# Rescheduling the first adaLN column reduction of each half into the attention unit loop (TensorE and VectorE)

A Trainium2 kernel in raw Bass, reviewed for correctness before it was run.

## The reference

~~~python
import jax, jax.numpy as jnp
from jax import lax
import numpy as np
D_MODEL = 1024
BATCH = 1
SEQ = 512
DEPTH = 2
N_MIXERS = 2
HEAD_DIM = 64
N_HEADS = D_MODEL // HEAD_DIM
DILATED_GROUPS = ((128, 1), (512, 4), (2048, 16))
N_GROUPS = len(DILATED_GROUPS)
ROPE_THETA = 500000.0
ROPE_DIM = HEAD_DIM // 4
BLK = 64
CONV_WIDTH = 3
FFN_HIDDEN = -(-8 * D_MODEL // (3 * 256)) * 256
NORM_EPS = 1e-6
NEG_INF = -1e30
kernel_name = "hybrid_dilated_attn_shortconv_adaln_encoder"
def rms_norm(x, g):
    xf = x.astype(jnp.float32)
    r = lax.rsqrt(jnp.mean(xf * xf, axis=-1, keepdims=True) + NORM_EPS)
    return (xf * r).astype(x.dtype) * g
def modulate(h, shift, scale):
    return h * (1 + scale) + shift
def rope_partial(x, pos):
    half = ROPE_DIM // 2
    inv = ROPE_THETA ** (-jnp.arange(half, dtype=jnp.float32) * (2.0 / ROPE_DIM))
    ang = pos.astype(jnp.float32)[:, None] * inv[None, :]
    cos = jnp.cos(ang)[None, :, None, :]
    sin = jnp.sin(ang)[None, :, None, :]
    xr = x[..., :ROPE_DIM].astype(jnp.float32)
    x1, x2 = xr[..., :half], xr[..., half:]
    rot = jnp.concatenate([x1 * cos - x2 * sin, x2 * cos + x1 * sin], axis=-1).astype(x.dtype)
    return jnp.concatenate([rot, x[..., ROPE_DIM:]], axis=-1)
def banded_window_attention(q, k, v, half_window):
    N, L, H, Dh = q.shape
    nb = -(-L // BLK)
    Lp = nb * BLK
    qb = jnp.pad(q, ((0, 0), (0, Lp - L), (0, 0), (0, 0))).reshape(N, nb, BLK, H, Dh)
    def neighbourhood(t):
        t = jnp.pad(t, ((0, 0), (BLK, Lp - L + BLK), (0, 0), (0, 0))).reshape(N, nb + 2, BLK, H, Dh)
        return jnp.concatenate([t[:, :-2], t[:, 1:-1], t[:, 2:]], axis=2)
    kb, vb = neighbourhood(k), neighbourhood(v)
    qpos = jnp.arange(nb)[:, None] * BLK + jnp.arange(BLK)[None, :]
    kpos = jnp.arange(nb)[:, None] * BLK - BLK + jnp.arange(3 * BLK)[None, :]
    kp = kpos[:, None, :]
    mask = (jnp.abs(qpos[:, :, None] - kp) <= half_window) & (kp >= 0) & (kp < L)
    s = jnp.einsum('nbqhd,nbkhd->nbhqk', qb, kb, preferred_element_type=jnp.float32) * (Dh ** -0.5)
    s = jnp.where(mask[None, :, None], s, NEG_INF)
    m = jnp.max(s, axis=-1, keepdims=True)
    p = jnp.exp(s - m)
    l = jnp.sum(p, axis=-1, keepdims=True)
    o = jnp.einsum('nbhqk,nbkhd->nbqhd', p.astype(v.dtype), vb, preferred_element_type=jnp.float32)
    o = o / jnp.transpose(l, (0, 1, 3, 2, 4))
    lse = jnp.transpose((m + jnp.log(l))[..., 0], (0, 1, 3, 2))
    o = o.reshape(N, Lp, H, Dh)[:, :L]
    lse = lse.reshape(N, Lp, H)[:, :L]
    return o, lse
def dilated_attention(q, k, v, dilation, half_window):
    B, S, H, Dh = q.shape
    L = S // dilation
    def split(t):
        return t.reshape(B, L, dilation, H, Dh).transpose(0, 2, 1, 3, 4).reshape(B * dilation, L, H, Dh)
    o, lse = banded_window_attention(split(q), split(k), split(v), half_window)
    o = o.reshape(B, dilation, L, H, Dh).transpose(0, 2, 1, 3, 4).reshape(B, S, H, Dh)
    lse = lse.reshape(B, dilation, L, H).transpose(0, 2, 1, 3).reshape(B, S, H)
    return o, lse
def dilated_mixture_mixer(h, w_qkv, w_o, pos):
    B, S, _ = h.shape
    qkv = (h @ w_qkv).reshape(B, S, N_GROUPS, 3, N_HEADS, HEAD_DIM)
    outs, lses = [], []
    for g, (window, dil) in enumerate(DILATED_GROUPS):
        q = rope_partial(qkv[:, :, g, 0], pos)
        k = rope_partial(qkv[:, :, g, 1], pos)
        o, lse = dilated_attention(q, k, qkv[:, :, g, 2], dil, window // (2 * dil))
        outs.append(o)
        lses.append(lse)
    wts = jax.nn.softmax(jnp.stack(lses, axis=0), axis=0)
    o = jnp.einsum('gbsh,gbshd->bshd', wts, jnp.stack(outs, axis=0))
    return o.reshape(B, S, D_MODEL).astype(h.dtype) @ w_o
def short_conv_mixer(h, w_in, conv_w, w_out):
    b_gate, c_gate, u = jnp.split(h @ w_in, 3, axis=-1)
    z = lax.conv_general_dilated(
        c_gate * u, conv_w[:, None, :], window_strides=(1,),
        padding=[((CONV_WIDTH - 1) // 2, (CONV_WIDTH - 1) // 2)],
        dimension_numbers=('NWC', 'WIO', 'NWC'), feature_group_count=D_MODEL)
    return (b_gate * z) @ w_out
def swiglu_ffn(h, w_in, w_out):
    g, u = jnp.split(h @ w_in, 2, axis=-1)
    return (jax.nn.silu(g) * u) @ w_out
def setup_inputs(seed: int = 0) -> dict:
    key = jax.random.key(seed)
    ks = jax.random.split(key, 16)
    D, F = D_MODEL, FFN_HIDDEN
    n_a = (DEPTH + N_MIXERS - 1) // N_MIXERS
    n_b = DEPTH // N_MIXERS
    nrm = lambda k, shape, fan: jax.random.normal(k, shape, jnp.float32) * (fan ** -0.5)
    return {
        "x": jax.random.normal(ks[0], (BATCH, SEQ, D), jnp.float32),
        "c": jax.random.normal(ks[1], (BATCH, D), jnp.float32),
        "attn_w_qkv": nrm(ks[2], (n_a, D, N_GROUPS * 3 * D), D),
        "attn_w_o": nrm(ks[3], (n_a, D, D), D),
        "conv_w_in": nrm(ks[4], (n_b, D, 3 * D), D),
        "conv_w": nrm(ks[5], (n_b, CONV_WIDTH, D), CONV_WIDTH),
        "conv_w_out": nrm(ks[6], (n_b, D, D), D),
        "ada_w": nrm(ks[7], (DEPTH, D, 6 * D), D),
        "ada_b": 0.02 * jax.random.normal(ks[8], (DEPTH, 6 * D), jnp.float32),
        "norm_mix_g": 1.0 + 0.02 * jax.random.normal(ks[9], (DEPTH, D), jnp.float32),
        "norm_ffn_g": 1.0 + 0.02 * jax.random.normal(ks[10], (DEPTH, D), jnp.float32),
        "ffn_w_in": nrm(ks[11], (DEPTH, D, 2 * F), D),
        "ffn_w_out": nrm(ks[12], (DEPTH, F, D), F),
        "final_g": 1.0 + 0.02 * jax.random.normal(ks[13], (D,), jnp.float32),
    }
def reference(x, c, attn_w_qkv, attn_w_o, conv_w_in, conv_w, conv_w_out, ada_w, ada_b,
              norm_mix_g, norm_ffn_g, ffn_w_in, ffn_w_out, final_g):
    pos = jnp.arange(x.shape[1], dtype=jnp.int32)
    cond = jax.nn.silu(c)
    for i in range(DEPTH):
        mod = (cond @ ada_w[i] + ada_b[i])[:, None, :]
        sh1, sc1, g1, sh2, sc2, g2 = jnp.split(mod, 6, axis=-1)
        h = modulate(rms_norm(x, norm_mix_g[i]), sh1, sc1)
        j = i // N_MIXERS
        if i % N_MIXERS == 0:
            y = dilated_mixture_mixer(h, attn_w_qkv[j], attn_w_o[j], pos)
        else:
            y = short_conv_mixer(h, conv_w_in[j], conv_w[j], conv_w_out[j])
        x = x + g1 * y
        h = modulate(rms_norm(x, norm_ffn_g[i]), sh2, sc2)
        x = x + g2 * swiglu_ffn(h, ffn_w_in[i], ffn_w_out[i])
    return rms_norm(x, final_g)
_drawn_inputs = setup_inputs
def setup_inputs(seed=0):
    import zlib
    import numpy as np
    out = dict(_drawn_inputs(seed))
    spreads = {}
    factors = {'norm_ffn_g': 2.885, 'norm_mix_g': 3.16, 'final_g': 2.779}
    for name, (base, spread) in spreads.items():
        noise = np.random.default_rng([zlib.crc32(name.encode()), seed]).standard_normal(out[name].shape)
        drawn = base * np.exp(spread * noise) if base else spread * noise
        out[name] = __import__('jax').numpy.asarray(drawn.astype(out[name].dtype))
    for name, factor in factors.items():
        out[name] = (out[name] * factor).astype(out[name].dtype)
    return out
~~~

## The kernel before

This version passed the check below.

Parts that the change does not touch are left out, as marked.

~~~python
from contextlib import ExitStack
import numpy as np
import concourse.bass as bass
from concourse import mybir
F32 = mybir.dt.float32
F32R = mybir.dt.float32r
ALU = mybir.AluOpType
ACT = mybir.ActivationFunctionType
AX_X = mybir.AxisListType.X
P = 128
D = 1024
S = 512
KT = D // P
F = 2816
FT = F // P
FH = FT // 2
DH = 64
GROUPS = 3
CLS = 4
EPS = 1e-6
SCALE = DH ** -0.5
NEG = -1e30
WIN = DH
WSTART = (0, 16, 48, 64)
HEAD_PAIRS = 4
BLOCKS = 8
SLAB = BLOCKS * P
RING = 3
HALF_SLABS = 36
WO0 = 2 * HALF_SLABS
FFN0 = WO0 + KT
FFN_SLABS = 2 * (2 * FH + FH)
CONV_IN = FFN0 + FFN_SLABS
CONV_OUT = CONV_IN + 3 * KT
FFN1 = CONV_OUT + KT
SLABS = FFN1 + FFN_SLABS
AJ = 512
ARING = 4
JOBS_START = 4
JOBS_L0 = 12
JOBS = 24
UNITS = 4 * 2 * CLS
STEPS = 6
LEAD = 12
TILE_UNIT = {(8 * n + 7 - LEAD) // STEPS: divmod(n + 6, 6) for n in range(6 * (HEAD_PAIRS - 1))}
ALONE = 8 * (HEAD_PAIRS - 1)
LAG = 2
FFO_SLAB = tuple((FH * m + FH - 1) // BLOCKS for m in range(KT))
V_BANK = ((0, 1, 2, 3), (4, 5, 0, 1), (2, 3, 4, 5))
CHUNKS_TILE = ((0, 1), (2, 3), (4,), (5,), (6,), (7,))
CHUNKS_UNIT = {2: (0, 1, 2, 3), 6: (4, 5, 6, 7)}
CHUNKS_FFN = tuple(tuple(divmod(c, 8) for c in range(a, b)) for a, b in ((0, 6), (6, 11), (11, 16)))
SETUP = 1 + 2 * 2 * GROUPS
LINKS_PAIR = 24
FFO_BANK = (0, 1, 2, 3, 4, 5, 4, 5)
# ... lines 56 to 58 left out
def encoder(nc, xT, cT, wstream, adaw, adab, gains, convw, masks, rope, ident, outT):
    with ExitStack() as ctx:
# ... lines 61 to 66 left out
        def sem(name):
            return ctx.enter_context(nc.semaphore(name))
# ... lines 69 to 91 left out
        V = sb("v", [P, GROUPS, CLS, S])
# ... lines 93 to 118 left out
        ps = ctx.enter_context(nc.psum_tensor("ps", [P, 8, 512], F32))
        flat = ps[:, :, :].rearrange("p b n -> p (b n)")
        MODB = 7
        SBANK, PTB, OB = 2, 4, 6
        NB = 6
# ... lines 124 to 182 left out
        def _(sp):
# ... lines 184 to 194 left out
            sp.dma_start(gain[:, :], gains).then_inc(small_in, 16)
            for job in range(JOBS_START):
                for k in range(8):
                    load_ada(job, k)
                    if job < 2 and k % 2:
                        t = 4 * job + k // 2
                        sp.dma_start(x[:, t, :], xT[:, t, :]).then_inc(x_in, 16)
                    if job == JOBS_START - 1 and k == 3:
                        load_slab(0, 0)
                if job == 0:
# ... lines 205 to 211 left out
            with sp.Fori(0, 2) as hf:
# ... lines 213 to 215 left out
                with sp.Fori(0, 4) as pr:
                    for c in range(6):
                        load_slab(hf * 12 + pr * 2 + 5, c)
                        for k in {1: (0, 1, 2, 3), 5: (4, 5, 6, 7)}.get(c, ()):
                            load_ada(JOBS_START + hf * 4 + pr, k)
            sp.wait_ge(hid_lo, KT)
            sp.dma_start(x[:, :, :], xT).then_inc(x_in, 16)
# ... lines 223 to 402 left out
        def _(dve):
# ... lines 404 to 414 left out
            def ada_chunk(job, k, par):
                dve.wait_ge(ada_in[k % ARING], job * 32 + 16 * (k // ARING) + 16)
                src = aring[:, k % ARING, :]
                if k == 0:
                    if isinstance(job, int) and 2 <= job < JOBS_START:
                        dve.wait_ge(ada_red, job - 1)
                    nc.vector.tensor_scalar(acc[:, par, :], src, cond[:, 0:1], None, ALU.mult).then_inc(ada_acc, 1)
                else:
                    dve.wait_ge(ada_acc, job * 8 + k)
                    nc.vector.scalar_tensor_tensor(out=acc[:, par, :], in0=src, scalar=cond[:, k:k + 1],
                                                   in1=acc[:, par, :],
                                                   op0=ALU.mult, op1=ALU.add).then_inc(ada_acc, 1)
            def mod_add(job, jobs):
                dve.wait_ge(ada_red, job + jobs)
                c = bass.ds(job * 4, 4 * jobs)
# ... lines 430 to 454 left out
                        nc.vector.scalar_tensor_tensor(out=sq[:, t, :], in0=x[:, t, :],
                                                       scalar=gain[:, KT * i + t:KT * i + t + 1],
                                                       in1=ps[:, NB, :], op0=ALU.mult,
                                                       op1=ALU.mult).then_inc(fin_ready, 1)
                        continue
                    if i * KT + t >= 2:
                        dve.wait_ge(h_ready, i * KT + t - 1)
                    nc.vector.scalar_tensor_tensor(out=xr[:, t % 2, :], in0=x[:, t, :],
                                                   scalar=aff[:, KT * i + t:KT * i + t + 1], in1=ps[:, NB, :],
                                                   op0=ALU.mult, op1=ALU.mult).then_inc(xr_ready, 1)
                    if t:
                        low_h(i, t - 1, vec - KT)
                if vec is not None:
                    low_h(i, KT - 1, vec - KT)
            def low_h(i, t, vec):
                dve.wait_ge(hhi_ready, i * KT + t + 1)
                nc.vector.scalar_tensor_tensor(out=hl[:, t, :], in0=xr[:, t % 2, :], scalar=modv[:, vec + t:vec + t + 1],
                                               in1=hh[:, t, :].bitcast(F32), op0=ALU.add,
                                               op1=ALU.subtract).then_inc(h_ready, 1)
            nc.vector.memset(eps[:, :], EPS)
            nc.vector.memset(ones[:, :], 1.0).then_inc(setup, 1)
            dve.wait_ge(cond_ready, 1)
            for job in range(JOBS_START):
                for k in range(8):
                    ada_chunk(job, k, job % 2)
                    if job == JOBS_START - 1 and k == 5:
                        inverse(0)
            mod_add(0, JOBS_START)
            norm(0, SC1)
            dve.wait_ge(h_ready, KT)
            for e in (0, 1):
                for b in (0, 1):
                    r = slice(DH * (1 - b), DH * (1 - b) + DH)
                    nc.vector.memset(k0l[e, b][r, :].bitcast(F32), 0.0).then_inc(setup, 1)
                    for g in (1, 2):
                        nc.vector.memset(qg[e, g, b][r, :], 0.0).then_inc(setup, 1)
            swap = [(j + 8) % 16 if j < 16 else j for j in range(32)]
            with dve.Fori(0, 2) as hf:
                enter(hf, HEAD_PAIRS * LINKS_PAIR)
                for g in range(GROUPS):
                    for tt in (2, 3):
                        if tt == 2:
                            dve.wait_ge(v_done, hf * 9 + 3 * g + 3)
                        else:
                            dve.wait_ge(slab_done, hf * HALF_SLABS + 4 * g + 4)
                        nc.vector.tensor_copy(V[:, g, tt, :], ps[:, V_BANK[g][tt], :]).then_inc(v_dve, 1)
                def chunks(pr, some):
                    for k in some:
                        ada_chunk(hf * 4 + (JOBS_START + pr), k, pr % 2)
                def rotate(pr, i):
                    g, is_k, e = i // 2, i % 2, pr % 2
                    dve.wait_ge(slab_done, hf * HALF_SLABS + (12 + 6 * pr + i + 1))
                    if i == 1 or i == 2:
                        dve.wait_ge(q0_hi, hf * 24 + (6 * pr + (2 if i == 1 else 6)))
                    if pr == 0 and i == 0:
                        dve.wait_ge(tables_in, 64)
                    nc.vector.tensor_tensor(ropeA[:, :], ps[:, i % 2, :], cosT[:, :],
                                            ALU.mult).then_inc(link_cos, 1)
                    nc.vector.stream_shuffle(ropeB[:, :], ps[:, i % 2, :], swap).then_inc(rope_read, 1)
                    dve.wait_ge(rope_read, hf * 24 + (6 * pr + i + 1))
                    link(nc.vector.tensor_tensor(ropeB[:, :], ropeB[:, :], sinT[:, :], ALU.mult))
                    dve.wait_ge(link_cos, hf * 24 + (6 * pr + i + 1))
                    if g == 0:
                        nc.vector.tensor_tensor(ropeA[:, :], ropeA[:, :], ropeB[:, :],
                                                ALU.add).then_inc(rope_raw, 1)
                        for b in (0, 1):
                            r, o = slice(DH * b, DH * b + DH), slice(DH * (1 - b), DH * (1 - b) + DH)
                            dve.wait_ge(q0_hi, hf * 24 + (6 * pr + 2 * is_k + b + 1))
                            if is_k:
                                link(nc.vector.tensor_tensor(k0l[e, b][r, :], ropeA[r, :],
                                                             k0h[e, b][r, :].bitcast(F32), ALU.subtract))
                            else:
                                link(nc.vector.tensor_tensor(
                                    q0[e, b][o, :].rearrange("p (r m) -> p r m", r=CLS), classes(ropeA[r, :]),
                                    q0[e, b][r, :].bitcast(F32).rearrange("p (r m) -> p r m", r=CLS),
                                    ALU.subtract))
                    elif is_k:
                        ins = nc.vector.tensor_tensor(kg[e, g][:, :].rearrange("p (r m) -> p r m", r=CLS),
                                                      classes(ropeA[:, :]), classes(ropeB[:, :]), ALU.add)
                        if g == 2:
                            ins.then_inc(qk_ready, 1)
                        else:
                            link(ins)
                    else:
                        for b in (0, 1):
                            r = slice(DH * b, DH * b + DH)
                            link(nc.vector.tensor_tensor(
                                qg[e, g, b][r, :].rearrange("p (r m) -> p r m", r=CLS),
                                classes(ropeA[r, :]), classes(ropeB[r, :]), ALU.add))
                def masked(u):
                    dve.wait_ge(s_done, hf * UNITS + (u + 1))
                    nc.vector.memset(turn[:, u % 4:u % 4 + 1], 0.0)
                    nc.vector.tensor_tensor_reduce(
                        Sb[:, u % 3, :], flat[:, s_bank(u) * 512:s_bank(u) * 512 + 768], mask[:, u % 4, :],
                        -SCALE, 3e38, ALU.add, ALU.min, nmax[:, u % 4:u % 4 + 1]).then_inc(s_read, 1)
                def normalise(u):
                    dve.wait_ge(exp_done, hf * UNITS + (u + 1))
                    link(nc.vector.reciprocal(rden[:, u % 4:u % 4 + 1], den[:, u % 4:u % 4 + 1]))
                    nc.vector.tensor_scalar(Sb[:, u % 3, :], Sb[:, u % 3, :], rden[:, u % 4:u % 4 + 1],
                                            None, ALU.mult).then_inc(prob_ready, 1)
                def take_t(u):
                    if u % 4 == 0 and u:
                        dve.wait_ge(pv_done, hf * 8 + u // 4)
                    dve.wait_ge(pt_done, hf * UNITS + (u + 1))
                    nc.vector.tensor_copy(PT12[:, :, u % 4, :],
                                          ps[:, PTB + 1, 0:256].rearrange("p (g n) -> p g n", g=2)
                                          ).then_inc(pt12_ready, 1)
                for i in range(6):
                    chunks(0, CHUNKS_TILE[i])
                    rotate(0, i)
                mod_add(hf * 4 + JOBS_START, 1)
                for u in range(-1, UNITS + LAG):
                    pr = u // 8 + 1
                    if 0 <= u < UNITS:
                        masked(u)
                    if 0 < u <= UNITS:
                        normalise(u - 1)
                    if pr < HEAD_PAIRS:
                        chunks(pr, CHUNKS_UNIT.get(u % 8, ()) if u >= 0 else ())
                    if u in TILE_UNIT:
                        rotate(*TILE_UNIT[u])
                    if u >= LAG:
                        take_t(u - LAG)
                    if u >= 0 and u % 8 == 7 and pr < HEAD_PAIRS:
                        mod_add(hf * 4 + (JOBS_START + pr), 1)
                leave(2)
            for t in range(KT):
                dve.wait_ge(hid_hi, t + 1)
                nc.vector.tensor_tensor(hl[:, t, :], x[:, t, :], hh[:, t, :].bitcast(F32),
                                        ALU.subtract).then_inc(hid_lo, 1)
            def residual(src, gvec, m):
                nc.vector.scalar_tensor_tensor(out=x[:, m, :], in0=src, scalar=modv[:, gvec + m:gvec + m + 1],
                                               in1=x[:, m, :], op0=ALU.mult, op1=ALU.add).then_inc(x_upd, 1)
            for m in range(KT):
                dve.wait_ge(slab_done, WO0 + m + 1)
                if m == 0:
                    dve.wait_ge(x_in, 16 * (KT + 1))
                residual(ps[:, m % 2, :], G1, m)
                if m:
                    add_square(1, m - 1)
            def ffn(i, base, layer, upd):
                norm(i, layer * L1 + SC2)
                for half in range(2):
                    n0 = base + half * 3 * FH
                    g0 = (HID_F1 if layer else HID_F0) + half * FH
                    gates = (2 * layer + half) * FH
                    def hidden(slabs, cnt, t, dst):
                        dve.wait_ge(slab_done, slabs)
                        dve.wait_ge(gate_ready, dst + (gates + 1))
                        gt = gate[:, t % 3, :]
                        link(nc.vector.tensor_tensor(gt, gt, ps[:, 2 * (t % 3) + 1, :], ALU.mult))
                        hi = hidh[:, bass.ds(dst, 1), :].rearrange("p a n -> p (a n)")
                        lo = hidl[:, bass.ds(dst, 1), :].rearrange("p a n -> p (a n)")
                        nc.vector.tensor_copy(hi, gt).then_inc(hid_hi, 1)
                        dve.wait_ge(hid_hi, cnt + 1)
                        nc.vector.tensor_tensor(lo, gt, hi.bitcast(F32), ALU.subtract).then_inc(hid_lo, 1)
                    with dve.Fori(0, 3) as it:
                        enter(it, 3 + (layer == 0))
                        job = it * 2 + (JOBS_L0 + half * 6)
                        for t in range(3):
                            if layer == 0:
                                for jj, k in CHUNKS_FFN[t]:
                                    ada_chunk(job + jj, k, jj)
                            hidden(it * 6 + (n0 + 2 * t + 2), it * 3 + (g0 + t), t, it * 3 + t)
                        if layer == 0:
                            mod_add(job, 2)
                        leave(3)
                    for t in range(9, FH):
                        hidden(n0 + 2 * t + 2, g0 + t, t, t)
                    for m in range(KT):
                        if m < KT - 1:
                            dve.wait_ge(ffo_done, (2 * layer + half) * (KT - 1) + m + 1)
                        else:
                            dve.wait_ge(slab_done, n0 + 3 * FH)
                        if half:
                            dve.wait_ge(x_upd, upd + m + 1)
                        residual(ps[:, FFO_BANK[m], :], layer * L1 + G2, m)
                        if half and m:
                            add_square(i + 1, m - 1)
            ffn(1, FFN0, 0, U_WO)
            norm(2, L1 + SC1)
            link(nc.vector.memset(cu[:, :], 0.0))
            with dve.Fori(0, KT // 2) as it:
                enter(it, 2 * 4)
                for t in range(2):
                    m = it * 2 + t
                    dve.wait_ge(slab_done, it * 6 + (CONV_IN + 3 * t + 3))
                    dve.wait_ge(cpy_ready, m + 1)
                    link(nc.vector.tensor_tensor(cu[:, 1:S + 1], cbuf[:, t, :], ps[:, 3 * t + 2, :], ALU.mult))
                    link(nc.vector.tensor_scalar(zb[:, :], cu[:, 0:S], cw[:, bass.ds(m * 3, 1)], None, ALU.mult))
                    for w in (1, 2):
                        link(nc.vector.scalar_tensor_tensor(out=zb[:, :], in0=cu[:, w:S + w],
                                                            scalar=cw[:, bass.ds(m * 3 + w, 1)], in1=zb[:, :],
                                                            op0=ALU.mult, op1=ALU.add))
                    nc.vector.tensor_tensor(zb[:, :], zb[:, :], ps[:, 3 * t, :], ALU.mult).then_inc(y_raw, 1)
                    dve.wait_ge(y_raw, m + 1)
                    hi = hidh[:, bass.ds(m, 1), :].rearrange("p a n -> p (a n)")
                    lo = hidl[:, bass.ds(m, 1), :].rearrange("p a n -> p (a n)")
                    nc.vector.tensor_copy(hi, zb[:, :]).then_inc(hid_hi, 1)
                    dve.wait_ge(hid_hi, m + (HID_CONV + 1))
                    nc.vector.tensor_tensor(lo, zb[:, :], hi.bitcast(F32), ALU.subtract).then_inc(hid_lo, 1)
                leave(KT // 2)
            for m in range(KT):
                dve.wait_ge(slab_done, CONV_OUT + m + 1)
                residual(ps[:, m % 2, :], L1 + G1, m)
                if m:
                    add_square(3, m - 1)
            ffn(3, FFN1, 1, U_CO)
            norm(4, None)
        @block.tensor
        def _(pe):
            def passes(out, w_hi, w_lo, a_hi, a_lo, first, last):
                nc.tensor.matmul(out, w_hi, a_hi, start=first, stop=False)
                nc.tensor.matmul(out, w_hi, a_lo, start=False, stop=False)
                return nc.tensor.matmul(out, w_lo, a_hi, start=False, stop=last)
            def slab(q, c):
                pe.wait_ge(lo_ready, 3 * q + c + 1)
                return c % RING
            def project(q, c, bank, ah=hh, al=hl, tiles=None):
                s = slab(q, c)
                for k in range(KT):
                    if tiles is not None:
                        pe.wait_ge(tiles[0], tiles[1] + k + 1)
                    last = passes(ps[:, bank, :], wblk(whi, s, k), wblk(wlo, s, k), ah[:, k, :], al[:, k, :],
                                  k == 0, k == KT - 1)
                last.then_inc(slab_done, 1)
            def project_two(q, c, bank, ready):
                for s in range(2):
                    slab(q, c + s)
                for k in range(KT):
                    pe.wait_ge(h_ready, ready + k + 1)
                    for s in range(2):
                        i = (c + s) % RING
                        last = passes(ps[:, bank + s, :], wblk(whi, i, k), wblk(wlo, i, k), hh[:, k, :], hl[:, k, :],
                                      k == 0, k == KT - 1)
                        if k == KT - 1:
                            last.then_inc(slab_done, 1)
            def reduce_ada(job, par):
                pe.wait_ge(ada_acc, job * 8 + 8)
                for c in range(AJ // P):
                    last = nc.tensor.matmul(ps[:, MODB, bass.ds(job * 4 + c, 1)], acc[:, par, c * P:c * P + P],
                                            ones[:, 0:1], start=True, stop=True)
                last.then_inc(ada_red, 1)
            def mean_square(i):
                pe.wait_ge(ssum_ready, i + 1)
                for t in range(CLS):
                    nc.tensor.matmul(ps[:, NB, t:t + 1], ssum[:, t * P:t * P + P], ones[:, 0:1],
                                     start=(t == 0), stop=False)
                pe.wait_ge(sq_ready, KT * (i + 1))
                for t in range(CLS):
                    last = nc.tensor.matmul(ps[:, NB, t:t + 1], sq[:, KT - 1, t * P:t * P + P], ones[:, 0:1],
                                            start=False, stop=(t == CLS - 1))
                last.then_inc(ssq_ready, 1)
                pe.wait_ge(rstd_ready, i + 1)
                for t in range(CLS):
                    last = nc.tensor.matmul(ps[:, NB, t * P:t * P + P], rstd[:, t:t + 1].to_broadcast([P, P]), idn[:, :],
                                            start=(t == 0), stop=(t == CLS - 1))
                last.then_inc(rb_ready, 1)
            def values(hf, n):
                pr, head = divmod(n, 2)
                units = hf * UNITS + (4 * n + 4)
                pe.wait_ge(pt0_ready, units * 2)
                pe.wait_ge(pt12_ready, units)
                if head == 0 and pr:
                    pe.wait_ge(o_ready, hf * 4 + pr)
                rows = slice(DH * head, DH * head + DH)
                cols = slice(pr * P + DH * head, pr * P + DH * head + DH)
                for g in (1, 2):
                    for r in range(CLS):
                        nc.tensor.matmul(ps[rows, OB, r * P:r * P + P], V[:, g, r, cols], PT12[:, g - 1, r, :],
                                         start=(g == 1 and r == 0), stop=False)
                out = ps[rows, OB, :].rearrange("p (r m) -> p r m", r=CLS)
                for t in range(CLS):
                    last = nc.tensor.matmul(out[:, :, WSTART[t]:WSTART[t] + WIN], V[:, 0, t, cols], PT0[:, t, :, :],
                                            start=False, stop=(t == CLS - 1))
                last.then_inc(pv_done, 1)
            pe.wait_ge(setup, 1)
            for job in range(JOBS_START):
                if job == JOBS_START - 1:
                    pe.wait_ge(id_in, 16)
                    mean_square(0)
                reduce_ada(job, job % 2)
            with pe.Fori(0, 2) as hf:
                for g in range(GROUPS):
                    for s in range(4):
                        sl = slab(hf * 12, 4 * g + s)
                        for tt in range(CLS):
                            if s == 0 and (g == 2 or (g == 1 and tt > 1)):
                                copied, n = (v_act, 2 * g + tt - 3) if tt > 1 else (v_dve, tt + 1)
                                pe.wait_ge(copied, hf * 6 + n)
                            for kk in range(2):
                                k = 2 * s + kk
                                if g == 0 and tt == 0:
                                    pe.wait_ge(h_ready, k + 1)
                                tok = slice(tt * P, tt * P + P) if g == 0 else slice(tt, S, CLS)
                                wh = whi[:, sl, kk * 512:kk * 512 + 512]
                                wl = wlo[:, sl, kk * 512:kk * 512 + 512]
                                out = ps[:, V_BANK[g][tt], :]
                                nc.tensor.matmul(out, hh[:, k, tok], wh, start=(k == 0), stop=False)
                                nc.tensor.matmul(out, hh[:, k, tok], wl, start=False, stop=False)
                                last = nc.tensor.matmul(out, hl[:, k, tok], wh, start=False, stop=(k == KT - 1))
                            if s == 3 and tt < 3:
                                last.then_inc(v_done, 1)
                        last.then_inc(slab_done, 1)
                def steps(first, last):
                    for step in range(first, last):
                        tile, k = divmod(step, KT)
                        c, bank = 12 + tile, tile % 2
                        if k == 0:
                            if tile >= 2:
                                pe.wait_ge(rope_read, hf * 24 + (tile - 1))
                            else:
                                pe.wait_ge(v_dve, hf * 6 + 4)
                            slab(hf * 12, c)
                        ins = passes(ps[:, bank, :], wblk(whi, c % RING, k), wblk(wlo, c % RING, k), hh[:, k, :],
                                     hl[:, k, :], k == 0, k == KT - 1)
                        if k == KT - 1:
                            ins.then_inc(slab_done, 1)
                def scores(u):
                    pr, head, r = u // 8, u // 4 % 2, u % 4
                    e = pr % 2
                    if u % 8 == 0:
                        pe.wait_ge(qk_ready, hf * 4 + (pr + 1))
                    if u == 0:
                        pe.wait_ge(v_act, hf * 6 + 6)
                        pe.wait_ge(v_dve, hf * 6 + 6)
                        pe.wait_ge(setup, SETUP)
                    elif u < ALONE:
                        pe.wait_ge(s_read, hf * UNITS + u)
                    elif u > ALONE:
                        pe.wait_ge(s_read, hf * UNITS + u - 1)
                    rs = slice(r * P, r * P + P)
                    bank = s_bank(u)
                    out = ps[:, bank, :]
                    nc.tensor.matmul(out, q0[e, head][:, rs], k0h[e, head][:, :], start=True, stop=False)
                    nc.tensor.matmul(out, q0[e, head][:, rs], k0l[e, head][:, :], start=False, stop=True)
                    for g in (1, 2):
                        last = nc.tensor.matmul(ps[:, bank + 1, (g - 1) * P:g * P], qg[e, g, head][:, rs],
                                                kg[e, g][:, rs], start=True, stop=True)
                    last.then_inc(s_done, 1)
                def transpose(u):
                    n = hf * UNITS + u
                    if u:
                        pe.wait_ge(pt0_ready, hf * (2 * UNITS) + 2 * u)
                        pe.wait_ge(pt12_ready, n)
                    pe.wait_ge(prob_ready, n + 1)
                    for b in range(6):
                        o = PTB * 512 + b * P
                        last = nc.tensor.transpose(flat[:, o:o + P], Sb[:, u % 3, b * P:b * P + P], idn[:, :])
                    last.then_inc(pt_done, 1)
                pair_steps = 6 * KT
                steps(0, pair_steps)
                reduce_ada(hf * 4 + JOBS_START, 0)
                steps(pair_steps, pair_steps + LEAD)
                for u in range(UNITS + LAG):
                    pr = u // 8 + 1
                    if u < UNITS:
                        scores(u)
                    if u % 8 == 7 and pr < HEAD_PAIRS:
                        reduce_ada(hf * 4 + (JOBS_START + pr), pr % 2)
                    step = pair_steps + LEAD + STEPS * u
                    steps(step, min(step + STEPS, HEAD_PAIRS * pair_steps))
                    if u % 4 == LAG and u > 4:
                        values(hf, u // 4 - 1)
                    if u >= LAG:
                        transpose(u - LAG)
                values(hf, 2 * HEAD_PAIRS - 1)
            for m in range(KT):
                if m >= 2:
                    pe.wait_ge(x_upd, m - 1)
                project(WO0 // 3, m, m % 2, tiles=(hid_lo, HID_O) if m == 0 else None)
            def ffn(i, base, layer, upd):
                mean_square(i)
                for half in range(2):
                    n0 = base + half * 3 * FH
                    g0 = (HID_F1 if layer else HID_F0) + half * FH
                    def pair(q, c, t, cnt, ready):
                        pe.wait_ge(hid_lo, cnt)
                        if ready is not None:
                            project_two(q, c, 0, ready)
                            return
                        for s in range(2):
                            project(q, c + s, 2 * (t % 3) + s)
                    if half == 1:
                        pe.wait_ge(x_upd, upd + KT)
                    with pe.Fori(0, 3) as it:
                        for t in range(3):
                            pair(it * 2 + n0 // 3, n0 % 3 + 2 * t, t, it * 3 + (g0 + t - 2),
                                 KT * i if half == 0 and t == 0 else None)
                            if layer == 0 and t:
                                reduce_ada(it * 2 + (JOBS_L0 + half * 6 + t - 1), t - 1)
                    for t in range(9, FH):
                        pair(0, n0 + 2 * t, t, g0 + t - 2, None)
                    for b in range(FH * KT):
                        m, k = divmod(b, FH)
                        n = n0 + 2 * FH + b // BLOCKS
                        if b % BLOCKS == 0:
                            s = slab(0, n)
                        if m == 0:
                            pe.wait_ge(hid_lo, g0 + max(k + 1, FH - 1))
                        if k == 0 and m >= 6:
                            pe.wait_ge(x_upd, upd + KT * half + m - 1)
                        last = passes(ps[:, FFO_BANK[m], :], wblk(whi, s, b % BLOCKS), wblk(wlo, s, b % BLOCKS),
                                      hidh[:, k, :], hidl[:, k, :], k == 0, k == FH - 1)
                        if k == FH - 1 and m < KT - 1:
                            last.then_inc(ffo_done, 1)
                        if b % BLOCKS == BLOCKS - 1:
                            last.then_inc(slab_done, 1)
            ffn(1, FFN0, 0, U_WO)
            mean_square(2)
            with pe.Fori(0, KT // 2) as it:
                for t in range(2):
                    pe.wait_ge(hid_lo, it * 2 + (HID_CONV + t - 1))
                    q, c = it * 2 + CONV_IN // 3, CONV_IN % 3 + 3 * t
                    if t == 0:
                        project_two(q, c, 0, 2 * KT)
                    for s in range(0 if t else 2, 3):
                        project(q, c + s, 3 * t + s)
            for m in range(KT):
                if m == 0:
                    pe.wait_ge(hid_lo, HID_CONV + KT - 1)
                if m >= 2:
                    pe.wait_ge(x_upd, U_F0 + m - 1)
                project(0, CONV_OUT + m, m % 2, hidh, hidl, tiles=(hid_lo, HID_CONV) if m == 0 else None)
            ffn(3, FFN1, 1, U_CO)
            mean_square(4)
def constants():
    m = np.arange(P)[:, None]
    masks = np.full((P, CLS, S + 2 * P), NEG, np.float32)
    for r in range(CLS):
        masks[:, r, :S][np.abs(CLS * m + r - np.arange(S)[None, :]) <= 64] = 0
        masks[:, r, S:S + P][np.abs(m - np.arange(P)[None, :]) <= 64] = 0
        masks[:, r, S + P:][(m - np.arange(P)[None, :]) % 4 == 0] = 0
    half = DH // 8
    inv = np.float32(500000.0) ** (-np.arange(half, dtype=np.float32) * np.float32(2.0 / (DH // 4)))
    ang = (np.arange(S, dtype=np.float32)[None, :] * inv[:, None]).astype(np.float32)
    rope = np.zeros((2, P, S), np.float32)
    rope[0] = 1
    for head in (0, DH):
        for part, sign in ((0, -1), (half, 1)):
            rope[0, head + part:head + part + half] = np.cos(ang)
            rope[1, head + part:head + part + half] = sign * np.sin(ang)
    return masks, rope, np.eye(P, dtype=np.float32)
def blocks(w):
    k, n = w.shape
    return w.reshape(k // P, P, n // P, P).transpose(2, 1, 0, 3).reshape(n // P, P, -1)
def feature_major(v):
    return np.ascontiguousarray(v.reshape(-1, P).T)
def weight_stream(qkv, wo, ffn_in, ffn_out, conv_in, conv_out):
    qkv = qkv.reshape(D, GROUPS, 3, D)
    out = []
    for half in range(2):
        for g in range(GROUPS):
            v = qkv[:, g, 2, half * 512:half * 512 + 512].reshape(4, 2, P, 512)
            out.append(v.transpose(0, 2, 1, 3).reshape(4, P, SLAB))
        for pair in range(4 * half, 4 * half + 4):
            for g in range(GROUPS):
                for which in range(2):
                    out.append(blocks(qkv[:, g, which, pair * P:pair * P + P]))
    out.append(blocks(wo))
    def ffn(w_in, w_out):
        for half in range(2):
            for t in range(half * FH, half * FH + FH):
                for o in (0, F):
                    out.append(blocks(w_in[:, o + t * P:o + t * P + P]))
            b = blocks(w_out[half * FH * P:(half + 1) * FH * P]).reshape(KT, P, FH, P)
            out.append(b.transpose(0, 2, 1, 3).reshape(FH, BLOCKS, P, P).transpose(0, 2, 1, 3).reshape(FH, P, SLAB))
    ffn(ffn_in[0], ffn_out[0])
    for m in range(KT):
# ... lines 924 to 930 left out
def kernel(x, c, attn_w_qkv, attn_w_o, conv_w_in, conv_w, conv_w_out, ada_w, ada_b, norm_mix_g, norm_ffn_g,
# ... lines 932 to 953 left out
    args = [nc.dram_tensor(k, v.shape, mybir.dt.from_np(v.dtype), kind="ExternalInput").ap() for k, v in arrays.items()]
    args.append(nc.dram_tensor("outT", (P, KT, S), F32, kind="ExternalOutput").ap())
# ... lines 956 to 959 left out
~~~

## The change

In each half of the attention phase, the ada job accumulated during the first head pair was reduced on TensorE between two runs of projection steps, and VectorE added its bias before the unit loop began. The change moves both into unit 1, so TensorE goes straight from pair 0's projections into the lead steps and VectorE goes straight from the last rotation of pair 0 into pair 1. The modulation columns are only needed after the attention loop, so finishing them a little later costs nothing. Order and count of the reductions are meant to stay as they were.

~~~diff
--- before.py
+++ after.py
@@ -561,9 +561,8 @@
                                           ).then_inc(pt12_ready, 1)
                 for i in range(6):
                     chunks(0, CHUNKS_TILE[i])
                     rotate(0, i)
-                mod_add(hf * 4 + JOBS_START, 1)
                 for u in range(-1, UNITS + LAG):
                     pr = u // 8 + 1
                     if 0 <= u < UNITS:
                         masked(u)
@@ -574,8 +573,10 @@
                     if u in TILE_UNIT:
                         rotate(*TILE_UNIT[u])
                     if u >= LAG:
                         take_t(u - LAG)
+                    if u == 1:
+                        mod_add(hf * 4 + JOBS_START, 1)
                     if u >= 0 and u % 8 == 7 and pr < HEAD_PAIRS:
                         mod_add(hf * 4 + (JOBS_START + pr), 1)
                 leave(2)
             for t in range(KT):
@@ -803,14 +804,15 @@
                         last = nc.tensor.transpose(flat[:, o:o + P], Sb[:, u % 3, b * P:b * P + P], idn[:, :])
                     last.then_inc(pt_done, 1)
                 pair_steps = 6 * KT
                 steps(0, pair_steps)
-                reduce_ada(hf * 4 + JOBS_START, 0)
                 steps(pair_steps, pair_steps + LEAD)
                 for u in range(UNITS + LAG):
                     pr = u // 8 + 1
                     if u < UNITS:
                         scores(u)
+                    if u == 1:
+                        reduce_ada(hf * 4 + JOBS_START, 0)
                     if u % 8 == 7 and pr < HEAD_PAIRS:
                         reduce_ada(hf * 4 + (JOBS_START + pr), pr % 2)
                     step = pair_steps + LEAD + STEPS * u
                     steps(step, min(step + STEPS, HEAD_PAIRS * pair_steps))
~~~

## The check

The check is the build for the chip, then a run in the instruction-level simulator with its race detector on. The run must end, and the outputs must be finite and agree with the reference within bounds. The ways it can end:

A. it passes
B. a data race: two accesses to the same memory (SBUF, PSUM or DRAM) that nothing orders, a PSUM bank conflict among them
C. a semaphore race: a wait that different increments can meet, or an increment or clear that is not ordered with a wait and can change what the wait sees
D. deadlock or hang: instructions wait on each other for ever, whether the build finds the cycle, the simulator stops, or the run times out
E. NaN or inf turns up in an output or on the way
F. wrong values: finite, but they differ from the reference by more than the check allows
G. a read of memory that was never written or still holds another tile's data, or an access out of bounds
H. the build refuses the kernel: no space, an operand or instruction that the hardware rules do not allow, or a check of the builder such as low-precision accumulation
I. the chip stops the program with an error

## The review, before the run

**Semaphore counts.** `ada_red` still rises in job order. In a half, TensorE reduces job `hf*4+4` at u=1 and the next three at u=7, 15 and 23. VectorE's `mod_add` waits for 5 at u=1 and 6 at u=7 in the first half, and for 9 and 10 in the second. Both `u == 1` tests are met once per trip. Safe.

**Deadlock.** At u=1 VectorE runs `masked(1)`, `normalise(0)`, `rotate(1, 2)`, then `mod_add`. TensorE runs `scores(1)`, the reduction, then steps 66 to 71.
- `scores(1)` needs `s_read` 1, from `masked(0)`.
- The reduction needs `ada_acc` at job*8+8, reached in `chunks(0, ...)`.
- `rotate(1, 2)` needs tile 8, which ends at step 71 and waits for nothing after `mod_add`.

No cycle.

**acc.** Half 0 of `acc` is next written by pair 2's chunk at u=10. That is after `mod_add` at u=1 has waited for the reduction. Half 1, written at u=2, was drained earlier. Safe.

**PSUM.** `MODB` is bank 7. Scores at u=1 should use banks 2 and 3 (the body of `s_bank` is not shown), transposes 4 and 5, values 6, projections 0 and 1. The reduction now falls inside tile 8's accumulation group, but `start=True` in bank 7 clears no bits in bank 0. The u=7 reduction already sits mid-tile. The next write of bank 7 waits for `ada_acc` from chunks at u=2 and 6, after the read. Safe.

**Link count.** Per pair there are 15 from `rotate` and 8 from `normalise`. One from `mod_add` makes `LINKS_PAIR = 24`, so `mod_add` evidently carries a link. The total of 96 per trip is unchanged. No TensorE wait shown uses the link semaphore.

**Values.** `modv` columns 16 to 47 are read only after the loop. Numerics are untouched.

**What the old position also did.** `mod_add` stood between `rotate(0, 5)` and `rotate(1, 0)`, and its link made VectorE wait for its own completion. `rotate(0, 5)` ends with `nc.vector.tensor_tensor(kg[e, g]..., classes(ropeA[:, :]), classes(ropeB[:, :]), ALU.add)`. For g=2 that takes `ins.then_inc(qk_ready, 1)` in place of `link(ins)`. VectorE never waits on `qk_ready`.

`TILE_UNIT` has n=0 at (7-12)//6 = -1, so the loop's first trip, u=-1, calls `rotate(1, 0)`. In that trip `masked`, `normalise`, `chunks` and `take_t` all do nothing. The next VectorE datapath instruction is therefore `tensor_tensor(ropeA[:, :], ps[:, i % 2, :], cosT[:, :], ...)`, followed by a shuffle into `ropeB`. Both overwrite what the `kg[0, 2]` add reads.

The only wait between them is `slab_done` at hf*36+19, the end of tile 6. Tile 6 needed `rope_read` 5, raised by the shuffle of `rotate(0, 4)`. That does not cover the add, so no semaphore orders its read before these writes.

Later pairs are protected. `rotate(1, 5)` is at u=5 and `rotate(2, 0)` at u=7, with linked reciprocals between. The same holds for 13 and 15.

**Does program order suffice?** The Trainium skill's VectorE page says the drain between operations does not make a same-engine read-after-write safe. This case is write-after-read, which an in-order stream would probably survive in value. The kernel nevertheless guards such cases by semaphore. `dve.wait_ge(h_ready, i * KT + t - 1)` protects `xr` from VectorE's own earlier read, and the `kg[e, 1]` add is linked before the next rotation. The remaining doubt is whether the detector accepts program order for a same-engine write-after-read.

**Least trusted place:** the boundary from `rotate(0, 5)` to `rotate(1, 0)`, on `ropeA` and `ropeB`.

Chances: A 0.36, B 0.56, C 0.02, D 0.02, E 0.005, F 0.02, G 0.005, H 0.005, I 0.005.

Forecast: B

## The result

The version failed with a data race.

~~~text
RaceCondition: Single-core race (core 0)
WRITE(rope_a_96) without proper synchronization with prior op READ(rope_a_96) which is DVE instruction #109, but this WRITE is only synchronized with DVE instructions through #108.
Prior Instruction I-2720 : DVE TensorTensor wait:S[link_cos]>=R[DVE_tmp_2639] out=[dt.float32@k2_0_93_set:[[512, 128], [1, 512]]] in=[dt.float32@rope_a_96_set:[[512, 128], [1, 4], [4, 128]], dt.float32@rope_b_97_set:[[512, 128], [1, 4], [4, 128]]] op=AluOpType.add  update:S[qk_ready]++1
Current Instruction I-2724 : DVE TensorTensor wait:S[slab_done]>=R[DVE_tmp_2721] out=[dt.float32@rope_a_96_set:[[512, 128], [1, 512]]] in=[dt.float32@ps_set:[[4096, 128], [1, 512]], dt.float32@cos_68_set:[[512, 128], [1, 512]]] op=AluOpType.mult  update:S[link_cos]++1
~~~

## The repair

A later version passed the same check. Against the failing version:

~~~diff
--- before.py
+++ after.py
@@ -500,18 +500,20 @@
                         nc.vector.tensor_copy(V[:, g, tt, :], ps[:, V_BANK[g][tt], :]).then_inc(v_dve, 1)
                 def chunks(pr, some):
                     for k in some:
                         ada_chunk(hf * 4 + (JOBS_START + pr), k, pr % 2)
                 def rotate(pr, i):
                     g, is_k, e = i // 2, i % 2, pr % 2
                     dve.wait_ge(slab_done, hf * HALF_SLABS + (12 + 6 * pr + i + 1))
                     if i == 1 or i == 2:
                         dve.wait_ge(q0_hi, hf * 24 + (6 * pr + (2 if i == 1 else 6)))
+                    if pr and i == 0:
+                        dve.wait_ge(qk_ready, hf * 4 + pr)
                     if pr == 0 and i == 0:
                         dve.wait_ge(tables_in, 64)
                     nc.vector.tensor_tensor(ropeA[:, :], ps[:, i % 2, :], cosT[:, :],
                                             ALU.mult).then_inc(link_cos, 1)
                     nc.vector.stream_shuffle(ropeB[:, :], ps[:, i % 2, :], swap).then_inc(rope_read, 1)
                     dve.wait_ge(rope_read, hf * 24 + (6 * pr + i + 1))
                     link(nc.vector.tensor_tensor(ropeB[:, :], ropeB[:, :], sinT[:, :], ALU.mult))
                     dve.wait_ge(link_cos, hf * 24 + (6 * pr + i + 1))
                     if g == 0:
~~~

## Why

**The fault.** The change deletes `mod_add(hf * 4 + JOBS_START, 1)` from between the last `rotate(0, i)` and the unit loop. That call was also the only thing there that ordered a read of `ropeA` and `ropeB` before their next write.

**The read.** `rotate(0, 5)` has g = 2 and `is_k` = 1. It ends with the `kg[e, g]` add, which reads `classes(ropeA[:, :])` and `classes(ropeB[:, :])`. For g = 2 the code takes `ins.then_inc(qk_ready, 1)` where g = 1 takes `link(ins)`. No VectorE code shown waits on `qk_ready`.

**The write.** In `TILE_UNIT`, n = 0 gives (7 - 12)//6 = -1 and `divmod(6, 6)` = (1, 0). So the loop's first trip, u = -1, calls `rotate(1, 0)`. In that trip `masked`, `normalise`, `take_t` and `mod_add` are excluded by their conditions, and `chunks` gets an empty tuple. The next VectorE operation is therefore the cosine product, which writes `ropeA`.

**The wait that does not help.** The cosine product waits only for `slab_done` at hf*36 + 19, the end of projection tile 6. That tile waited for `rope_read` at hf*24 + 5, raised by the shuffle of `rotate(0, 4)`. This lies before the add.

**The message.** I-2720 is an add into a `k2_0` buffer that raises `qk_ready`: the `kg[0, 2]` add. I-2724 waits on `slab_done` and writes `rope_a` from `ps` and `cos`: the cosine product. Buffer e = 0 belongs to pairs 0 and 2. For pair 2 the add falls at u = 13 and the next rotation at u = 15, with linked reciprocals between them, so the pair in the message is pair 0. The write is ordered only "through #108", and the read is #109, one instruction short.

That fits the last earlier wait covering the linked sine product, which stands just before the add in `rotate`. It is an inference, since the numbering is not printed.

**Why the old position passed.** The rest of `mod_add` and the body of `link` are left out above. The count `LINKS_PAIR = 24` leaves one link per pair for `mod_add`, after 15 in `rotate` and 8 in `normalise`. A wait for the completion of a later VectorE instruction covers the add too, if the detector counts an engine's instructions as a prefix. The wording "through #108" suggests that it does.

**The repair.** The two added lines are the whole repair:

- `if pr and i == 0:`
- `dve.wait_ge(qk_ready, hf * 4 + pr)`

`qk_ready` rises once per pair, at the end of `rotate(pr, 5)`. Before `rotate(pr, 0)` it has been raised hf*4 + pr times, so the value is exact. The producer is earlier on the same engine, so the wait cannot deadlock.

The wait stands before the cosine product and the shuffle, so it orders the add before the writes of both `ropeA` and `ropeB`. This is a true ordering through the reader's own completion, not a silencing of the check.

For pr = 2 and 3 it repeats an order that linked reciprocals already give: `rotate(1, 5)` is at u = 5 and `rotate(2, 0)` at u = 7, and likewise 13 and 15. The moved `mod_add` and `reduce_ada` stay at u = 1 and the version passes, so the check accepts their new place.

**Not settled.** The message names `ropeA` only. That `ropeB` raced in the same way follows from the code and is not run.

## On a chip

Harm is doubtful and not run on a chip: this is a write-after-read between consecutive VectorE operations, so the later write would have to overtake the earlier operation's reads. The Trainium skill's page "VectorE: DVE Perf Modes" reports stale data for a same-engine read-after-write without a semaphore and gives no measurement for a write-after-read. Nothing shown therefore proves either damage or safety.

## The review in hindsight

The forecast of B was right, and so was the pair of instructions. The deciding step was to ask "What the old position also did" instead of checking only the moved calls. From there the review evaluated `TILE_UNIT` at u = -1, found that trip otherwise empty on VectorE, and followed the one remaining wait, `slab_done` at hf*36+19, back to `rope_read` 5, short of the add.

It left 0.36 on a pass because it was unsure whether "the detector accepts program order for a same-engine write-after-read". Its own evidence already leaned the other way: the kernel guards `xr` with `h_ready` against VectorE's own earlier read, and links the `kg[e, 1]` add. The run confirms that reading. No real flaw in the argument.

## What to carry to other kernels

When a call is moved or deleted, list what its completion wait ordered for its neighbours, not only what the call itself needs. For every scratch buffer used on both sides of the old place, find a wait that covers the last reader's completion. Here the race detector demanded it for a write-after-read on VectorE alone; program order did not satisfy it. A reader whose increment goes to a semaphore that its own engine never waits on, as with `qk_ready` here, is the place to look first.
